# A change to a kernel

A Trainium2 kernel in Tile for eight cores. Each change is traced through the code before it is run; then its result is given, and at the end why.

## The reference

~~~python
import math
import jax, jax.numpy as jnp
from jax import lax
import numpy as np
D_MODEL = 2048
BATCH = 1
SEQ = 512
DEPTH = 1
CHUNK = 64
Q_BLOCK = 128
HEAD_DIM = 128
D_MIX = D_MODEL
D_SB = D_MIX // 2
D_CH = D_MIX - D_SB
N_HEADS_SB = D_SB // HEAD_DIM
N_HEADS_CH = D_CH // HEAD_DIM
LEFT_CHUNKS = 8
BAND = LEFT_CHUNKS + 1
REL_CLIP = 256
N_REL = REL_CLIP + CHUNK
D_IN = 4 * D_SB + 4 * D_CH
NORM_EPS = 1e-6
NEG_BIG = -1e30
kernel_name = "hybrid_stickbreak_chunkband_trunk"
def rms_norm(x, g):
    xf = x.astype(jnp.float32)
    y = xf * lax.rsqrt(jnp.mean(xf * xf, axis=-1, keepdims=True) + NORM_EPS)
    return (y * g.astype(jnp.float32)).astype(x.dtype)
def split_heads(t, n_heads):
    b, s, _ = t.shape
    return t.reshape(b, s, n_heads, HEAD_DIM).transpose(0, 2, 1, 3)
def merge_heads(t):
    b, h, s, d = t.shape
    return t.transpose(0, 2, 1, 3).reshape(b, s, h * d)
def stick_breaking_attention(q, k, v):
    seq = q.shape[2]
    scale = q.shape[-1] ** -0.5
    outs = []
    for blk in range(seq // Q_BLOCK):
        t0 = blk * Q_BLOCK
        t1 = t0 + Q_BLOCK
        qb = q[:, :, t0:t1]
        kb = k[:, :, :t1]
        vb = v[:, :, :t1]
        z = jnp.einsum('bhtd,bhsd->bhts', qb, kb).astype(jnp.float32) * scale
        t_idx = jnp.arange(t0, t1)[:, None]
        s_idx = jnp.arange(t1)[None, :]
        causal = s_idx < t_idx
        log_stay = jnp.where(causal, jax.nn.log_sigmoid(-z), 0.0)
        after = lax.cumsum(log_stay, axis=3, reverse=True) - log_stay
        w = jnp.where(causal, jnp.exp(jax.nn.log_sigmoid(z) + after), 0.0)
        outs.append(jnp.einsum('bhts,bhsd->bhtd', w.astype(v.dtype), vb))
    return jnp.concatenate(outs, axis=2)
def chunk_band_attention(q, k, v, q_gain, k_gain, rel_table):
    b, h, seq, d = q.shape
    nc = seq // CHUNK
    q = rms_norm(q, q_gain)
    k = rms_norm(k, k_gain)
    qc = q.reshape(b, h, nc, CHUNK, d)
    pad = ((0, 0), (0, 0), (LEFT_CHUNKS * CHUNK, 0), (0, 0))
    kc = jnp.pad(k, pad).reshape(b, h, nc + LEFT_CHUNKS, CHUNK, d)
    vc = jnp.pad(v, pad).reshape(b, h, nc + LEFT_CHUNKS, CHUNK, d)
    band_idx = jnp.arange(nc)[:, None] + jnp.arange(BAND)[None, :]
    kband = kc[:, :, band_idx].reshape(b, h, nc, BAND * CHUNK, d)
    vband = vc[:, :, band_idx].reshape(b, h, nc, BAND * CHUNK, d)
    scores = jnp.einsum('bhcid,bhcpd->bhcip', qc, kband).astype(jnp.float32) * (d ** -0.5)
    i_pos = np.arange(CHUNK)[:, None]
    p_pos = np.arange(BAND * CHUNK)[None, :]
    dist = LEFT_CHUNKS * CHUNK + i_pos - p_pos
    rel_idx = np.clip(dist, -(CHUNK - 1), REL_CLIP) + (CHUNK - 1)
    bias = rel_table.astype(jnp.float32)[:, rel_idx]
    scores = scores + bias[None, :, None]
    valid = jnp.repeat(band_idx >= LEFT_CHUNKS, CHUNK, axis=1)
    scores = jnp.where(valid[None, None, :, None, :], scores, NEG_BIG)
    probs = jax.nn.softmax(scores, axis=-1)
    out = jnp.einsum('bhcip,bhcpd->bhcid', probs.astype(v.dtype), vband)
    return out.reshape(b, h, seq, d)
def setup_float32(seed: int = 0) -> dict:
    key = jax.random.key(0)
    ks = jax.random.split(key, 8)
    x = jax.random.normal(ks[0], (BATCH, SEQ, D_MODEL), jnp.float32)
    norm_g = 1.0 + 0.02 * jax.random.normal(ks[1], (DEPTH, D_MODEL), jnp.float32)
    w_in = jax.random.normal(ks[2], (DEPTH, D_MODEL, D_IN), jnp.float32) * D_MODEL ** -0.5
    q_norm_g = 1.0 + 0.02 * jax.random.normal(ks[3], (DEPTH, HEAD_DIM), jnp.float32)
    k_norm_g = 1.0 + 0.02 * jax.random.normal(ks[4], (DEPTH, HEAD_DIM), jnp.float32)
    rel_bias = 0.1 * jax.random.normal(ks[5], (DEPTH, N_HEADS_CH, N_REL), jnp.float32)
    w_out = jax.random.normal(ks[6], (DEPTH, D_MIX, D_MODEL), jnp.float32) * D_MIX ** -0.5
    return {"x": x, "norm_g": norm_g, "w_in": w_in, "q_norm_g": q_norm_g,
            "k_norm_g": k_norm_g, "rel_bias": rel_bias, "w_out": w_out}
def reference_float32(x, norm_g, w_in, q_norm_g, k_norm_g, rel_bias, w_out):
    splits = np.cumsum([D_SB, D_SB, D_SB, D_SB, D_CH, D_CH, D_CH])
    for layer in range(DEPTH):
        h = rms_norm(x, norm_g[layer])
        proj = jnp.einsum('bsd,de->bse', h, w_in[layer])
        qa, ka, va, ga, qb, kb, vb, gb = jnp.split(proj, splits, axis=-1)
        ya = stick_breaking_attention(split_heads(qa, N_HEADS_SB),
                                      split_heads(ka, N_HEADS_SB),
                                      split_heads(va, N_HEADS_SB))
        yb = chunk_band_attention(split_heads(qb, N_HEADS_CH),
                                  split_heads(kb, N_HEADS_CH),
                                  split_heads(vb, N_HEADS_CH),
                                  q_norm_g[layer], k_norm_g[layer], rel_bias[layer])
        mixed = jnp.concatenate([merge_heads(ya) * jax.nn.silu(ga),
                                 merge_heads(yb) * jax.nn.silu(gb)], axis=-1)
        x = x + jnp.einsum('bse,ed->bsd', mixed, w_out[layer])
    return x
_drawn_inputs = setup_float32
def setup_float32(seed=0):
    import zlib
    import numpy as np
    out = dict(_drawn_inputs(seed))
    spreads = {}
    factors = {'norm_g': 6.422, 'q_norm_g': 8.0, 'k_norm_g': 8.0, 'rel_bias': 8.0}
    for name, (base, spread) in spreads.items():
        noise = np.random.default_rng([zlib.crc32(name.encode()), seed]).standard_normal(out[name].shape)
        drawn = base * np.exp(spread * noise) if base else spread * noise
        out[name] = __import__('jax').numpy.asarray(drawn.astype(out[name].dtype))
    for name, factor in factors.items():
        out[name] = (out[name] * factor).astype(out[name].dtype)
    return out
def setup_inputs():
    return {k: jnp.asarray(v).astype(jnp.bfloat16) for k, v in setup_float32(0).items()}
def reference(**inputs):
    out = reference_float32(**{k: v.astype(jnp.float32) for k, v in inputs.items()})
    return jax.tree.map(lambda v: v.astype(jnp.bfloat16), out)
~~~

## The kernel

This version passes the check below.

~~~python
import math
import concourse.bass as bass
from concourse import mybir
from concourse.libnrt import (
    PhysicalAddress,
    get_dma_mask_from_physical,
    logical_to_physical_core_id,
)
BF = mybir.dt.bfloat16
F32 = mybir.dt.float32
F32R = mybir.dt.float32r
ALU = mybir.AluOpType
ACT = mybir.ActivationFunctionType
AX = mybir.AxisListType
ENG = mybir.EngineType
ALL = [list(range(8))]
EPS = 1e-6
SCALE = 128 ** -0.5
NEG = -1e30
QA, KA, VA, GA, QB, KB, VB, GB = range(8)
XCH = [(256 * c, 256) for c in range(8)]
ZOFF = {0: 0, 1: 512, 3: 896, 2: 1024}
def input_shard_spec():
    mesh = ("core_a", "core_b", "hbm")
    return {"w_out": (None, None, mesh), "rel_bias": (None, mesh, None)}
def kernel(tc, ins, outs):
    nc = tc.nc
    x, w_in, w_out = ins["x"], ins["w_in"], ins["w_out"]
    out = outs[0]
    def order(later, earlier):
        tc.add_manual_dep(
            later.ins,
            earlier.ins.name,
            mybir.DependencyInfo(mybir.DependencyClass.NoSync, mybir.DependencyReason.DATA),
            reason="one accumulation bank",
        )
    with (
        tc.sbuf_pool(name="c", bufs=1) as P,
        tc.sbuf_pool(name="rot", bufs=4) as R,
        tc.psum_pool(name="acc", bufs=3) as PA,
        tc.psum_pool(name="tr", bufs=2) as PT,
        tc.psum_pool(name="zz", bufs=1) as PZ,
        tc.tile_pool(name="dram", bufs=1, space=bass.MemoryType.DRAM) as PD,
    ):
        def bank(name):
            return PA.tile([128, 512], F32, name=name, tag="bank")
        def small(name, dt=F32):
            return PT.tile([128, 512], dt, name=name, tag="tr")
        ones_b = P.tile([128, 512], BF, name="ones_b")
        nc.vector.memset(ones_b[:], 1.0)
        ident = P.tile([128, 128], BF, name="ident")
        nc.gpsimd.affine_select(out=ident[:], in_=ones_b[:, :128], pattern=[[1, 128]], compare_op=ALU.is_equal, fill=0.0, base=0, channel_multiplier=-1)
        vecs = P.tile([18, 128], BF, name="vecs")
        xs = P.tile([128, 4, 2048], BF, name="xs")
        xv = x[0].rearrange("(tb p) d -> p tb d", p=128)
        def load_x(eng, c):
            o, n = XCH[c]
            eng.dma_start(out=xs[:, :, o:o + n], in_=xv[:, :, o:o + n])
        load_x(nc.scalar, 0)
        nc.scalar.dma_start(out=vecs[0:16, :], in_=ins["norm_g"][0].rearrange("(k p) -> k p", p=128))
        nc.scalar.preload_act_table_set("natural_log_exp_and_others")
        pid = nc.sync.partition_id()
        wv = w_in[0].rearrange("(k p) (s h c) -> p k s h c", p=128, s=8, h=8)
        wa = [P.tile([128, 3, 128], BF, name=f"wa{k}") for k in range(16)]
        wb = {s: P.tile([128, 16, 128], BF, name=f"wb{s}") for s in (KB, QB, GA, GB, VB)}
        def load_wa(k):
            nc.sync.dma_start(out=wa[k][:], in_=wv[:, k, 0:3, bass.ds(pid, 1), :].rearrange("p s o c -> p s (o c)"))
        load_wa(0)
        load_wa(1)
        for c in range(1, 8):
            load_x(nc.sync, c)
            load_wa(2 * c)
            load_wa(2 * c + 1)
        for s in (KB, QB, GA, GB, VB):
            nc.sync.dma_start(out=wb[s][:], in_=wv[:, :, s, bass.ds(pid, 1), :].rearrange("p k o c -> p k (o c)"))
        wo = P.tile([128, 16, 256], BF, name="wo")
        nc.sync.dma_start(out=wo[:], in_=w_out[0].rearrange("(k p) n -> p k n", p=128))
        xres = P.tile([128, 4, 256], BF, name="xres")
        nc.sync.dma_start(
            out=xres[:],
            in_=x[0].rearrange("(tb p) (r n) -> p tb r n", p=128, r=8)[:, :, bass.ds(pid, 1), :].rearrange("p t o n -> p t (o n)"),
        )
        row = P.tile([1, 768], BF, name="row")
        nc.gpsimd.dma_start(out=row[:, 64:384], in_=ins["rel_bias"][0])
        nc.gpsimd.dma_start(out=vecs[16:17, :], in_=ins["q_norm_g"][:, :])
        nc.gpsimd.dma_start(out=vecs[17:18, :], in_=ins["k_norm_g"][:, :])
        neg_b = P.tile([128, 128], BF, name="neg_b")
        nc.vector.memset(neg_b[:], -1.0)
        zero_b = P.tile([128, 128], BF, name="zero_b")
        nc.vector.memset(zero_b[:], 0.0)
        cst = P.tile([128, 2], F32, name="cst")
        nc.vector.memset(cst[:, 0:1], EPS)
        nc.vector.memset(cst[:, 1:2], math.log(EPS))
        anti = P.tile([128, 128], BF, name="anti")
        nc.gpsimd.affine_select(out=anti[:], in_=ones_b[:, :128], pattern=[[1, 128]], compare_op=ALU.is_equal, fill=0.0, base=-127, channel_multiplier=1)
        tri = P.tile([128, 128], BF, name="tri")
        nc.gpsimd.affine_select(out=tri[:], in_=neg_b[:], pattern=[[-1, 128]], compare_op=ALU.is_gt, fill=0.0, base=0, channel_multiplier=1)
        causal = P.tile([128, 128], BF, name="causal")
        nc.gpsimd.affine_select(out=causal[:], in_=zero_b[:], pattern=[[1, 128]], compare_op=ALU.is_gt, fill=NEG, base=0, channel_multiplier=-1)
        ident_r = P.tile([128, 128], F32R, name="ident_r")
        nc.vector.tensor_copy(ident_r[:], ident[:])
        nc.gpsimd.tensor_copy(row[:, 0:64], row[:, 64:128])
        nc.gpsimd.tensor_copy(row[:, 384:768], row[:, 383:384].to_broadcast([1, 384]))
        ext = PD.tile([1, 768], BF, name="ext")
        nc.gpsimd.dma_start(out=ext[:], in_=row[:])
        hank = P.tile([128, 512], BF, name="hank")
        e = ext[:]
        nc.gpsimd.dma_start(out=hank[:], in_=bass.AP(e.tensor, e.offset, [[1, 128], [1, 512]]))
        nc.gpsimd.memset(hank[0:64, 0:64], NEG)
        recv_sb = [P.tile([128, 8, 256], BF, name=f"recv_sb{h}") for h in range(2)]
        recv_ch = [P.tile([128, 8, 256], BF, name=f"recv_ch{h}") for h in range(2)]
        fin = [P.tile([128, 7, 256], BF, name=f"fin{t}") for t in range(4)]
        with (
            tc.collective(replica_groups=ALL, shared_outs=[*(r[:] for r in recv_sb + recv_ch), *(f[:] for f in fin)], sems=8) as cc,
            tc.manual_schedule(engines={ENG.PE, ENG.Activation, ENG.DVE}),
        ):
            mm = nc.tensor.matmul
            warm = small("warm")
            for n in (512, 512, 512, 512, 256):
                mm(warm[:, :n], lhsT=ones_b[:, :128], rhs=ones_b[:, :n], start=True, stop=True)
            gcol = P.tile([128, 18], F32, name="gcol")
            gps = small("gps", BF)
            nc.tensor.transpose(gps[:, 0:16], vecs[0:16, :], ident[0:16, 0:16])
            nc.vector.tensor_copy(gcol[:, 0:16], gps[:, 0:16])
            xg = [P.tile([128, 512], BF, name=f"xg{k}") for k in range(16)]
            pa_ps = PZ.tile([128, 1536], F32, name="pa_ps", tag="z")
            ka_ps, qa_ps = (pa_ps[:, i * 512:(i + 1) * 512] for i in range(2))
            va_ps = bank("va_ps")
            def xpose(k):
                tp = small(f"tp{k}", BF)
                for tb in range(4):
                    nc.tensor.transpose(tp[:, tb * 128:(tb + 1) * 128], xs[:, tb, k * 128:(k + 1) * 128], ident[:])
                nc.vector.tensor_scalar(out=xg[k][:], in0=tp[:], scalar1=gcol[:, k:k + 1], scalar2=None, op0=ALU.mult)
            def proj_a(k):
                st, sp = k == 0, k == 15
                mm(ka_ps, lhsT=wa[k][:, KA, :], rhs=xg[k][:], start=st, stop=sp)
                mm(qa_ps, lhsT=wa[k][:, QA, :], rhs=xg[k][:], start=st, stop=sp)
                first = None
                for tb in range(4):
                    sl = slice(tb * 128, (tb + 1) * 128)
                    m = mm(va_ps[:, sl], lhsT=xg[k][:, sl], rhs=wa[k][:, VA, :], start=st and tb == 0, stop=sp, skip_group_check=True)
                    if st and tb:
                        order(m, first)
                    first = first or m
            ssq = P.tile([128, 4, 8], F32, name="ssq")
            for c, (o, n) in enumerate(XCH):
                for tb in range(4):
                    junk = R.tile([128, 512], BF, name=f"junk{c}_{tb}", tag="junk")
                    nc.scalar.activation(out=junk[:, :n], in_=xs[:, tb, o:o + n], func=ACT.Square, accum_out=ssq[:, tb, c:c + 1])
            for k in range(14):
                xpose(k)
                if k:
                    proj_a(k - 1)
            ms = P.tile([128, 4], F32, name="ms")
            nc.vector.tensor_reduce(out=ms[:], in_=ssq[:], axis=AX.X, op=ALU.add)
            lnv = P.tile([128, 4], F32, name="lnv")
            nc.scalar.activation(out=lnv[:], in_=ms[:], func=ACT.Ln, scale=1.0 / 2048, bias=cst[:, 0:1])
            xpose(14)
            lhi = P.tile([128, 4], F32R, name="lhi")
            nc.vector.tensor_copy(lhi[:], lnv[:])
            llo = P.tile([128, 4], F32R, name="llo")
            nc.vector.tensor_tensor(out=llo[:], in0=lnv[:], in1=lhi[:], op=ALU.subtract)
            rstd = P.tile([128, 4], F32, name="rstd")
            nc.scalar.activation(out=rstd[:], in_=lnv[:], func=ACT.Exp, scale=-0.5)
            proj_a(13)
            xpose(15)
            proj_a(14)
            rb_ps = small("rb_ps")
            first = None
            for tb in range(4):
                sl = slice(tb * 128, (tb + 1) * 128)
                for part in (lhi, llo):
                    m = mm(rb_ps[:, sl], lhsT=part[:, tb:tb + 1].to_broadcast([128, 128]), rhs=ident_r[:], start=first is None, stop=part is llo, skip_group_check=True)
                    if first is not None:
                        order(m, first)
                    first = m
            rstd_b = P.tile([128, 512], F32, name="rstd_b")
            nc.scalar.activation(out=rstd_b[:], in_=rb_ps[:], func=ACT.Exp, scale=-0.5)
            proj_a(15)
            acc = {}
            def proj_b(seg, ks):
                if seg not in acc:
                    acc[seg] = bank(f"acc{seg}")
                for k in ks:
                    mm(acc[seg][:], lhsT=wb[seg][:, k, :], rhs=xg[k][:], start=k == 0, stop=k == 15)
            gps2 = small("gps2", BF)
            nc.tensor.transpose(gps2[:, 0:18], vecs[:], ident[0:18, 0:18])
            ka = P.tile([128, 512], F32R, name="ka")
            nc.vector.tensor_tensor(out=ka[:], in0=ka_ps, in1=rstd_b[:], op=ALU.mult)
            qa = P.tile([128, 512], F32R, name="qa")
            nc.vector.scalar_tensor_tensor(out=qa[:], in0=qa_ps, scalar=SCALE, in1=rstd_b[:], op0=ALU.mult, op1=ALU.mult)
            va = P.tile([128, 4, 128], BF, name="va")
            for tb in range(4):
                nc.scalar.activation(out=va[:, tb, :], in_=va_ps[:, tb * 128:(tb + 1) * 128], func=ACT.Copy, scale=rstd[:, tb:tb + 1])
            eps_b = P.tile([128, 512], F32, name="eps_b")
            nc.scalar.activation(out=eps_b[:], in_=rb_ps[:], func=ACT.Exp, bias=cst[:, 1:2])
            nc.vector.tensor_scalar(out=gcol[:, 16:17], in0=gps2[:, 16:17], scalar1=SCALE, scalar2=None, op0=ALU.mult)
            nc.vector.tensor_copy(gcol[:, 17:18], gps2[:, 17:18])
            sq, ss, rr, nrm = {}, {}, {}, {}
            def hn_square(seg):
                sq[seg] = P.tile([128, 512], BF, name=f"sq{seg}")
                nc.scalar.activation(out=sq[seg][:], in_=acc[seg][:], func=ACT.Square)
            def hn_sum(seg):
                ss[seg] = small(f"ss{seg}")
                mm(ss[seg][:], lhsT=ones_b[:, :128], rhs=sq[seg][:], start=True, stop=True)
            def hn_mean(seg):
                rr[seg] = P.tile([128, 512], F32, name=f"rr{seg}")
                nc.vector.scalar_tensor_tensor(out=rr[seg][:], in0=ss[seg][:], scalar=1.0 / 128, in1=eps_b[:], op0=ALU.mult, op1=ALU.add)
            def hn_rsqrt(seg):
                nc.scalar.activation(out=rr[seg][:], in_=rr[seg][:], func=ACT.Ln)
                nc.scalar.activation(out=rr[seg][:], in_=rr[seg][:], func=ACT.Exp, scale=-0.5)
            def hn_scale(seg, col):
                nrm[seg] = P.tile([128, 512], F32R, name=f"n{seg}")
                nc.vector.scalar_tensor_tensor(out=nrm[seg][:], in0=acc[seg][:], scalar=gcol[:, col:col + 1], in1=rr[seg][:], op0=ALU.mult, op1=ALU.mult)
            gl, th, sg = {}, {}, {}
            def gate_scale(seg):
                gl[seg] = P.tile([128, 512], F32, name=f"gl{seg}")
                nc.vector.tensor_tensor(out=gl[seg][:], in0=acc[seg][:], in1=rstd_b[:], op=ALU.mult)
            def gate_tanh(seg):
                th[seg] = P.tile([128, 512], F32, name=f"th{seg}")
                nc.scalar.activation(out=th[seg][:], in_=gl[seg][:], func=ACT.Tanh, scale=0.5)
            def gate_mul(seg):
                sg[seg] = P.tile([128, 512], F32, name=f"sg{seg}")
                nc.vector.scalar_tensor_tensor(out=sg[seg][:], in0=th[seg][:], scalar=1.0, in1=gl[seg][:], op0=ALU.add, op1=ALU.mult)
            X, Y = slice(512, 1280), slice(0, 512)
            az = P.tile([128, 1280], F32, name="az")
            spt = P.tile([128, 1280], BF, name="spt")
            lst = P.tile([128, 1280], F32, name="lst")
            wt = P.tile([128, 1280], BF, name="wt")
            proj_b(KB, range(7))
            zt = PZ.tile([128, 1536], F32, name="zt", tag="z")
            for i in (3, 1, 2, 0):
                o, n = ZOFF[i], 512 - 128 * i
                mm(zt[:, o:o + n], lhsT=ka[:, i * 128:(i + 1) * 128], rhs=qa[:, i * 128:], start=True, stop=False, skip_group_check=True)
                mm(zt[:, o:o + 128], lhsT=ident[:], rhs=causal[:], start=False, stop=True, skip_group_check=True)
            for sl in (X, Y):
                nc.scalar.activation(out=az[:, sl], in_=zt[:, sl], func=ACT.Abs)
            for sl in (X, Y):
                nc.scalar.activation(out=az[:, sl], in_=az[:, sl], func=ACT.Exp, scale=-1.0)
            for sl in (X, Y):
                nc.scalar.activation(out=az[:, sl], in_=az[:, sl], func=ACT.Ln, bias=1.0)
                nc.vector.scalar_tensor_tensor(out=spt[:, sl], in0=zt[:, sl], scalar=0.0, in1=az[:, sl], op0=ALU.max, op1=ALU.add)
            proj_b(KB, range(7, 16))
            hn_square(KB)
            proj_b(QB, range(10))
            hn_sum(KB)
            for sl in (X, Y):
                nc.vector.scalar_tensor_tensor(out=lst[:, sl], in0=zt[:, sl], scalar=0.0, in1=az[:, sl], op0=ALU.min, op1=ALU.subtract)
            hn_mean(KB)
            proj_b(QB, range(10, 16))
            hn_square(QB)
            hn_rsqrt(KB)
            def after(i):
                o, n = ZOFF[i], 512 - 128 * i
                for j in range(i, 4):
                    oj = ZOFF[j]
                    mm(zt[:, o + (j - i) * 128:o + n], lhsT=(tri if j == i else neg_b)[:, :128], rhs=spt[:, oj:oj + 512 - 128 * j], start=j == i, stop=j == 3, skip_group_check=True)
            after(3)
            after(1)
            hn_sum(QB)
            hn_mean(QB)
            after(2)
            after(0)
            hn_scale(KB, 17)
            hn_rsqrt(QB)
            nc.vector.tensor_tensor(out=lst[:, X], in0=zt[:, X], in1=lst[:, X], op=ALU.add)
            hn_scale(QB, 16)
            nc.vector.tensor_tensor(out=lst[:, Y], in0=zt[:, Y], in1=lst[:, Y], op=ALU.add)
            nc.scalar.preload_act_table_set("exp_and_others")
            for sl in (X, Y):
                nc.scalar.activation(out=wt[:, sl], in_=lst[:, sl], func=ACT.Exp)
            proj_b(GA, range(10))
            kn, qn = nrm[KB], nrm[QB]
            s01, s2, s3 = small("s01"), small("s2"), bank("s3")
            sct = {0: s01[:, 0:128], 1: s01[:, 128:384], 2: s2[:, 0:384], 3: s3[:]}
            def scores(tb, prev=None):
                n, t = 128 * (tb + 1), sct[tb]
                m = mm(t, lhsT=qn[:, tb * 128:n], rhs=kn[:, :n], start=True, stop=False, skip_group_check=True)
                if prev is not None:
                    order(m, prev)
                for sb in range(tb + 1):
                    d = tb - sb
                    m = mm(t[:, sb * 128:(sb + 1) * 128], lhsT=hank[:, d * 128:(d + 1) * 128], rhs=anti[:], start=False, stop=sb == tb, skip_group_check=True)
                return m
            ps, nmax, den = {}, {}, {}
            def row_max(tb):
                nmax[tb] = P.tile([128, 1], F32, name=f"nmax{tb}")
                nc.vector.tensor_reduce(out=nmax[tb][:], in_=sct[tb], axis=AX.X, op=ALU.max, negate=True)
            def row_exp(tb):
                ps[tb] = P.tile([128, 128 * (tb + 1)], BF, name=f"p{tb}")
                den[tb] = P.tile([128, 1], F32, name=f"den{tb}")
                nc.scalar.activation(out=ps[tb][:], in_=sct[tb], func=ACT.Exp, bias=nmax[tb][:], accum_out=den[tb][:])
            def row_div(tb):
                nc.vector.reciprocal(den[tb][:], den[tb][:])
                nc.vector.tensor_scalar(out=ps[tb][:], in0=ps[tb][:], scalar1=den[tb][:], scalar2=None, op0=ALU.mult)
            scores(3)
            scores(2)
            scores(1, scores(0))
            for tb in (3, 2, 0, 1):
                row_max(tb)
            for tb in (3, 2, 0, 1):
                row_exp(tb)
            row_div(3)
            proj_b(GA, range(10, 15))
            ya = PZ.tile([128, 1536], F32, name="ya", tag="z")
            for i in range(4):
                mm(ya[:, i * 128:512], lhsT=va[:, i, :], rhs=wt[:, ZOFF[i]:ZOFF[i] + 512 - 128 * i], start=i == 0, stop=i == 3, skip_group_check=True)
            proj_b(GA, range(15, 16))
            gate_scale(GA)
            gate_tanh(GA)
            row_div(2)
            gate_mul(GA)
            proj_b(GB, range(0, 8))
            for h in range(2):
                sl = slice(h * 256, (h + 1) * 256)
                mixa = P.tile([128, 256], BF, name=f"mixa{h}")
                nc.vector.scalar_tensor_tensor(out=mixa[:], in0=ya[:, sl], scalar=0.5, in1=sg[GA][:, sl], op0=ALU.mult, op1=ALU.mult)
                cc.remote_dma_broadcast_einops(recv_sb[h][:], mixa[:], remote_sem=cc.sems[h], repeat="R p f -> S p R f")
                cc.wait_inc(cc.sems[h], 16, acquire=[recv_sb[h][:]])
            row_div(0)
            row_div(1)
            pT = {}
            def p_xpose(tb):
                tp = small(f"ptp{tb}", BF)
                n = 128 * (tb + 1)
                for sb in range(tb + 1):
                    nc.tensor.transpose(tp[:, sb * 128:(sb + 1) * 128], ps[tb][:, sb * 128:(sb + 1) * 128], ident[:])
                q = P.tile([128, n], BF, name=f"pT{tb}")
                nc.vector.tensor_copy(q[:], tp[:, :n])
                pT[tb] = q
            p_xpose(3)
            proj_b(GB, range(8, 10))
            p_xpose(2)
            proj_b(GB, range(10, 12))
            p_xpose(0)
            proj_b(GB, range(12, 14))
            p_xpose(1)
            proj_b(GB, range(14, 16))
            gate_scale(GB)
            gate_tanh(GB)
            gate_mul(GB)
            vb = [P.tile([128, 128], BF, name=f"vb{tb}") for tb in range(4)]
            def v_proj(tb):
                vps = bank(f"vb_ps{tb}")
                for k in range(16):
                    mm(vps[:, :128], lhsT=xg[k][:, tb * 128:(tb + 1) * 128], rhs=wb[VB][:, k, :], start=k == 0, stop=k == 15)
                nc.scalar.activation(out=vb[tb][:], in_=vps[:, :128], func=ACT.Copy, scale=rstd[:, tb:tb + 1])
            def mix_b(h):
                yps = small(f"yb_ps{h}")
                prev = None
                for tb in (2 * h, 2 * h + 1):
                    for sb in range(tb + 1):
                        o = tb % 2 * 128
                        m = mm(yps[:, o:o + 128], lhsT=vb[sb][:], rhs=pT[tb][:, sb * 128:(sb + 1) * 128], start=prev is None, stop=sb == tb, skip_group_check=True)
                        if prev is not None:
                            order(m, prev)
                        prev = m
                mb = P.tile([128, 256], BF, name=f"mb{h}")
                nc.vector.scalar_tensor_tensor(out=mb[:], in0=yps[:, :256], scalar=0.5, in1=sg[GB][:, h * 256:(h + 1) * 256], op0=ALU.mult, op1=ALU.mult)
                cc.remote_dma_broadcast_einops(recv_ch[h][:], mb[:], remote_sem=cc.sems[2 + h], repeat="R p f -> S p R f")
                cc.wait_inc(cc.sems[2 + h], 16, acquire=[recv_ch[h][:]])
            ops, ots = {}, []
            def out_a(tb):
                ops[tb] = bank(f"o_ps{tb}")
                o = tb % 2 * 128
                for r in range(8):
                    mm(ops[tb][:, :256], lhsT=recv_sb[tb // 2][:, r, o:o + 128], rhs=wo[:, r, :], start=r == 0, stop=False)
            def out_b(tb):
                o = tb % 2 * 128
                for r in range(8):
                    mm(ops[tb][:, :256], lhsT=recv_ch[tb // 2][:, r, o:o + 128], rhs=wo[:, 8 + r, :], start=False, stop=r == 7)
                ot = P.tile([128, 256], BF, name=f"ot{tb}")
                nc.vector.tensor_tensor(out=ot[:], in0=ops[tb][:, :256], in1=xres[:, tb, :], op=ALU.add)
                ots.append(ot)
            v_proj(0)
            v_proj(1)
            v_proj(2)
            mix_b(0)
            v_proj(3)
            out_a(0)
            mix_b(1)
            out_a(1)
            out_a(2)
            out_b(0)
            out_b(1)
            out_a(3)
            out_b(2)
            out_b(3)
            for arm in tc.SwitchCoreId([ENG.Pool], n=128):
                def phys(rank):
                    return logical_to_physical_core_id(arm.logical - arm.logical % 8 + rank, arm.node_id_4)
                me = arm.logical % 8
                dst = phys(0)
                if me:
                    pa = PhysicalAddress.from_phys(dst, node_id=arm.node_id_4)
                    for tb in range(4):
                        cc.remote_dma(
                            fin[tb][:, me - 1, :], ots[tb][:], remote_sem=cc.sems[4 + tb],
                            pid=pa.pnc, routing_id=pa.rid, dma_engine_mask=get_dma_mask_from_physical(phys(me), dst),
                        )
                else:
                    for tb in range(4):
                        inc = sum(bin(get_dma_mask_from_physical(phys(r), dst)).count("1") for r in range(1, 8))
                        cc.wait_inc(cc.sems[4 + tb], inc, acquire=[fin[tb][:]])
            with tc.If(pid == 0):
                for tb in range(4):
                    rows = slice(tb * 128, (tb + 1) * 128)
                    nc.sync.dma_start(out=out[0, rows, 0:256], in_=ots[tb][:])
                    nc.sync.dma_start(out=out[0, rows, 256:2048], in_=fin[tb][:].rearrange("p r n -> p (r n)"))
~~~

## The check

Each version is built for the chip and then run in the instruction-level simulator with its race detector on. The run must end, and the outputs must be finite and agree with the reference within bounds. A version can fail by a data race, a semaphore race, a deadlock, NaN or inf, wrong values, a read of memory that it has not written, or a refusal by the build. The simulator fills memory that was never written with NaN and refuses most reads of bytes that still belong to an earlier tile. Tile gives a tile its slot at its first write; tiles of one tag take their slots in the order in which the code first writes them, while other ready work may be reordered; a deadlock over slots is found when the kernel is built.

## Change 1, to the kernel above

~~~diff
--- before.py
+++ after.py
@@ -18,7 +18,7 @@
 SCALE = 128 ** -0.5
 NEG = -1e30
 QA, KA, VA, GA, QB, KB, VB, GB = range(8)
-XCH = [(256 * c, 256) for c in range(8)]
+XCH = [(256 * c, 256) for c in range(4)]
 ZOFF = {0: 0, 1: 512, 3: 896, 2: 1024}
 def input_shard_spec():
     mesh = ("core_a", "core_b", "hbm")
@@ -57,21 +57,34 @@
             o, n = XCH[c]
             eng.dma_start(out=xs[:, :, o:o + n], in_=xv[:, :, o:o + n])
         load_x(nc.scalar, 0)
+        load_x(nc.scalar, 1)
         nc.scalar.dma_start(out=vecs[0:16, :], in_=ins["norm_g"][0].rearrange("(k p) -> k p", p=128))
         nc.scalar.preload_act_table_set("natural_log_exp_and_others")
         pid = nc.sync.partition_id()
         wv = w_in[0].rearrange("(k p) (s h c) -> p k s h c", p=128, s=8, h=8)
-        wa = [P.tile([128, 3, 128], BF, name=f"wa{k}") for k in range(16)]
-        wb = {s: P.tile([128, 16, 128], BF, name=f"wb{s}") for s in (KB, QB, GA, GB, VB)}
+        wa = [P.tile([128, 4, 128], BF, name=f"wa{k}") for k in range(16)]
+        wb = {s: P.tile([128, 16, 128], BF, name=f"wb{s}") for s in (KB, QB, GB, VB)}
+        xo = P.tile([128, 4, 128], BF, name="xo")
         def load_wa(k):
-            nc.sync.dma_start(out=wa[k][:], in_=wv[:, k, 0:3, bass.ds(pid, 1), :].rearrange("p s o c -> p s (o c)"))
+            return nc.sync.dma_start(out=wa[k][:], in_=wv[:, k, 0:4, bass.ds(pid, 1), :].rearrange("p s o c -> p s (o c)"))
         load_wa(0)
+        nc.sync.dma_start(
+            out=xo[:],
+            in_=x[0].rearrange("(tb p) (k n) -> p tb k n", p=128, n=128)[:, :, bass.ds(pid + 8, 1), :].rearrange("p t o n -> p t (o n)"),
+        )
         load_wa(1)
-        for c in range(1, 8):
-            load_x(nc.sync, c)
-            load_wa(2 * c)
-            load_wa(2 * c + 1)
-        for s in (KB, QB, GA, GB, VB):
+        load_x(nc.sync, 2)
+        load_wa(2)
+        load_wa(3)
+        load_x(nc.sync, 3)
+        for k in range(4, 8):
+            load_wa(k)
+        held = load_wa(8)
+        for k in range(9, 16):
+            load_wa(k)
+        for k in range(0, 16, 4):
+            nc.sync.dma_start(out=wb[KB][:, k:k + 4, :], in_=wv[:, k:k + 4, KB, bass.ds(pid, 1), :].rearrange("p k o c -> p k (o c)"))
+        for s in (QB, GB, VB):
             nc.sync.dma_start(out=wb[s][:], in_=wv[:, :, s, bass.ds(pid, 1), :].rearrange("p k o c -> p k (o c)"))
         wo = P.tile([128, 16, 256], BF, name="wo")
         nc.sync.dma_start(out=wo[:], in_=w_out[0].rearrange("(k p) n -> p k n", p=128))
@@ -105,13 +118,13 @@
         nc.gpsimd.dma_start(out=ext[:], in_=row[:])
         hank = P.tile([128, 512], BF, name="hank")
         e = ext[:]
-        nc.gpsimd.dma_start(out=hank[:], in_=bass.AP(e.tensor, e.offset, [[1, 128], [1, 512]]))
-        nc.gpsimd.memset(hank[0:64, 0:64], NEG)
+        nc.sync.dma_start(out=hank[:], in_=bass.AP(e.tensor, e.offset, [[1, 128], [1, 512]]))
         recv_sb = [P.tile([128, 8, 256], BF, name=f"recv_sb{h}") for h in range(2)]
+        recv_x = P.tile([128, 8, 520], BF, name="recv_x")
         recv_ch = [P.tile([128, 8, 256], BF, name=f"recv_ch{h}") for h in range(2)]
         fin = [P.tile([128, 7, 256], BF, name=f"fin{t}") for t in range(4)]
         with (
-            tc.collective(replica_groups=ALL, shared_outs=[*(r[:] for r in recv_sb + recv_ch), *(f[:] for f in fin)], sems=8) as cc,
+            tc.collective(replica_groups=ALL, shared_outs=[recv_x[:], *(r[:] for r in recv_sb + recv_ch), *(f[:] for f in fin)], sems=9) as cc,
             tc.manual_schedule(engines={ENG.PE, ENG.Activation, ENG.DVE}),
         ):
             mm = nc.tensor.matmul
@@ -131,10 +144,12 @@
                 for tb in range(4):
                     nc.tensor.transpose(tp[:, tb * 128:(tb + 1) * 128], xs[:, tb, k * 128:(k + 1) * 128], ident[:])
                 nc.vector.tensor_scalar(out=xg[k][:], in0=tp[:], scalar1=gcol[:, k:k + 1], scalar2=None, op0=ALU.mult)
+            acc = {GA: bank("ga_ps")}
             def proj_a(k):
                 st, sp = k == 0, k == 15
                 mm(ka_ps, lhsT=wa[k][:, KA, :], rhs=xg[k][:], start=st, stop=sp)
                 mm(qa_ps, lhsT=wa[k][:, QA, :], rhs=xg[k][:], start=st, stop=sp)
+                mm(acc[GA][:], lhsT=wa[k][:, GA, :], rhs=xg[k][:], start=st, stop=sp)
                 first = None
                 for tb in range(4):
                     sl = slice(tb * 128, (tb + 1) * 128)
@@ -142,29 +157,51 @@
                     if st and tb:
                         order(m, first)
                     first = first or m
-            ssq = P.tile([128, 4, 8], F32, name="ssq")
-            for c, (o, n) in enumerate(XCH):
+            ssq = P.tile([128, 4, 4], F32, name="ssq")
+            xm = P.tile([128, 520], BF, name="xm")
+            ssm = xm[:, 512:520].bitcast(F32)
+            def squares(src, n, dst, name):
                 for tb in range(4):
-                    junk = R.tile([128, 512], BF, name=f"junk{c}_{tb}", tag="junk")
-                    nc.scalar.activation(out=junk[:, :n], in_=xs[:, tb, o:o + n], func=ACT.Square, accum_out=ssq[:, tb, c:c + 1])
-            for k in range(14):
+                    junk = R.tile([128, 256], BF, name=f"junk{name}_{tb}", tag="junk")
+                    nc.scalar.activation(out=junk[:, :n], in_=src[:, tb, :], func=ACT.Square, accum_out=dst[:, tb:tb + 1])
+            for c in (0, 1, None, 2, 3):
+                if c is None:
+                    squares(xo[:], 128, ssm, "o")
+                else:
+                    o, n = XCH[c]
+                    squares(xs[:, :, o:o + n], n, ssq[:, :, c], c)
+            xpose(0)
+            xpose(1)
+            proj_a(0)
+            tpo = small("tpo", BF)
+            for tb in range(4):
+                nc.tensor.transpose(tpo[:, tb * 128:(tb + 1) * 128], xo[:, tb, :], ident[:])
+            own = nc.vector.tensor_copy(xm[:, :512], tpo[:])
+            tc.add_manual_dep(
+                held.ins, own.ins.name, mybir.DependencyInfo(mybir.DependencyClass.Sync, mybir.DependencyReason.SCHED_ONLY), reason="the broadcast's turn on the queues"
+            )
+            cc.remote_dma_broadcast_einops(recv_x[:], xm[:], remote_sem=cc.sems[8], repeat="R p f -> S p R f")
+            cc.wait_inc(cc.sems[8], 16, acquire=[recv_x[:]])
+            for k in range(2, 8):
                 xpose(k)
-                if k:
-                    proj_a(k - 1)
-            ms = P.tile([128, 4], F32, name="ms")
-            nc.vector.tensor_reduce(out=ms[:], in_=ssq[:], axis=AX.X, op=ALU.add)
+                proj_a(k - 1)
+            proj_a(7)
+            for r in range(8):
+                nc.vector.tensor_scalar(out=xg[8 + r][:], in0=recv_x[:, r, :512], scalar1=gcol[:, 8 + r:9 + r], scalar2=None, op0=ALU.mult)
+            ms = P.tile([128, 2, 4], F32, name="ms")
+            nc.vector.tensor_reduce(out=ms[:, 0, :], in_=ssq[:], axis=AX.X, op=ALU.add)
+            nc.vector.tensor_reduce(out=ms[:, 1, :], in_=recv_x[:, :, 512:520].bitcast(F32).rearrange("p r t -> p t r"), axis=AX.X, op=ALU.add)
+            nc.vector.tensor_tensor(out=ms[:, 0, :], in0=ms[:, 0, :], in1=ms[:, 1, :], op=ALU.add)
             lnv = P.tile([128, 4], F32, name="lnv")
-            nc.scalar.activation(out=lnv[:], in_=ms[:], func=ACT.Ln, scale=1.0 / 2048, bias=cst[:, 0:1])
-            xpose(14)
+            nc.scalar.activation(out=lnv[:], in_=ms[:, 0, :], func=ACT.Ln, scale=1.0 / 2048, bias=cst[:, 0:1])
+            rstd = P.tile([128, 4], F32, name="rstd")
+            nc.scalar.activation(out=rstd[:], in_=lnv[:], func=ACT.Exp, scale=-0.5)
             lhi = P.tile([128, 4], F32R, name="lhi")
             nc.vector.tensor_copy(lhi[:], lnv[:])
             llo = P.tile([128, 4], F32R, name="llo")
             nc.vector.tensor_tensor(out=llo[:], in0=lnv[:], in1=lhi[:], op=ALU.subtract)
-            rstd = P.tile([128, 4], F32, name="rstd")
-            nc.scalar.activation(out=rstd[:], in_=lnv[:], func=ACT.Exp, scale=-0.5)
-            proj_a(13)
-            xpose(15)
-            proj_a(14)
+            for k in range(8, 13):
+                proj_a(k)
             rb_ps = small("rb_ps")
             first = None
             for tb in range(4):
@@ -176,15 +213,20 @@
                     first = m
             rstd_b = P.tile([128, 512], F32, name="rstd_b")
             nc.scalar.activation(out=rstd_b[:], in_=rb_ps[:], func=ACT.Exp, scale=-0.5)
-            proj_a(15)
-            acc = {}
+            gps2 = small("gps2", BF)
+            nc.tensor.transpose(gps2[:, 0:18], vecs[:], ident[0:18, 0:18])
+            nc.vector.tensor_scalar(out=gcol[:, 16:17], in0=gps2[:, 16:17], scalar1=SCALE, scalar2=None, op0=ALU.mult)
+            nc.vector.tensor_copy(gcol[:, 17:18], gps2[:, 17:18])
+            nc.vector.memset(hank[0:64, 0:64], NEG)
+            eps_b = P.tile([128, 512], F32, name="eps_b")
+            nc.scalar.activation(out=eps_b[:], in_=rb_ps[:], func=ACT.Exp, bias=cst[:, 1:2])
+            for k in range(13, 16):
+                proj_a(k)
             def proj_b(seg, ks):
                 if seg not in acc:
                     acc[seg] = bank(f"acc{seg}")
                 for k in ks:
                     mm(acc[seg][:], lhsT=wb[seg][:, k, :], rhs=xg[k][:], start=k == 0, stop=k == 15)
-            gps2 = small("gps2", BF)
-            nc.tensor.transpose(gps2[:, 0:18], vecs[:], ident[0:18, 0:18])
             ka = P.tile([128, 512], F32R, name="ka")
             nc.vector.tensor_tensor(out=ka[:], in0=ka_ps, in1=rstd_b[:], op=ALU.mult)
             qa = P.tile([128, 512], F32R, name="qa")
@@ -192,10 +234,6 @@
             va = P.tile([128, 4, 128], BF, name="va")
             for tb in range(4):
                 nc.scalar.activation(out=va[:, tb, :], in_=va_ps[:, tb * 128:(tb + 1) * 128], func=ACT.Copy, scale=rstd[:, tb:tb + 1])
-            eps_b = P.tile([128, 512], F32, name="eps_b")
-            nc.scalar.activation(out=eps_b[:], in_=rb_ps[:], func=ACT.Exp, bias=cst[:, 1:2])
-            nc.vector.tensor_scalar(out=gcol[:, 16:17], in0=gps2[:, 16:17], scalar1=SCALE, scalar2=None, op0=ALU.mult)
-            nc.vector.tensor_copy(gcol[:, 17:18], gps2[:, 17:18])
             sq, ss, rr, nrm = {}, {}, {}, {}
             def hn_square(seg):
                 sq[seg] = P.tile([128, 512], BF, name=f"sq{seg}")
@@ -227,7 +265,7 @@
             spt = P.tile([128, 1280], BF, name="spt")
             lst = P.tile([128, 1280], F32, name="lst")
             wt = P.tile([128, 1280], BF, name="wt")
-            proj_b(KB, range(7))
+            proj_b(KB, range(5))
             zt = PZ.tile([128, 1536], F32, name="zt", tag="z")
             for i in (3, 1, 2, 0):
                 o, n = ZOFF[i], 512 - 128 * i
@@ -239,37 +277,42 @@
                 nc.scalar.activation(out=az[:, sl], in_=az[:, sl], func=ACT.Exp, scale=-1.0)
             for sl in (X, Y):
                 nc.scalar.activation(out=az[:, sl], in_=az[:, sl], func=ACT.Ln, bias=1.0)
+            gate_scale(GA)
+            proj_b(KB, range(5, 16))
+            for sl in (X, Y):
                 nc.vector.scalar_tensor_tensor(out=spt[:, sl], in0=zt[:, sl], scalar=0.0, in1=az[:, sl], op0=ALU.max, op1=ALU.add)
-            proj_b(KB, range(7, 16))
+            for sl in (X, Y):
+                nc.vector.scalar_tensor_tensor(out=lst[:, sl], in0=zt[:, sl], scalar=0.0, in1=az[:, sl], op0=ALU.min, op1=ALU.subtract)
             hn_square(KB)
-            proj_b(QB, range(10))
+            proj_b(QB, range(8))
             hn_sum(KB)
-            for sl in (X, Y):
-                nc.vector.scalar_tensor_tensor(out=lst[:, sl], in0=zt[:, sl], scalar=0.0, in1=az[:, sl], op0=ALU.min, op1=ALU.subtract)
             hn_mean(KB)
-            proj_b(QB, range(10, 16))
-            hn_square(QB)
             hn_rsqrt(KB)
-            def after(i):
+            hn_scale(KB, 17)
+            proj_b(QB, range(8, 13))
+            for i in (3, 1, 2, 0):
                 o, n = ZOFF[i], 512 - 128 * i
                 for j in range(i, 4):
                     oj = ZOFF[j]
                     mm(zt[:, o + (j - i) * 128:o + n], lhsT=(tri if j == i else neg_b)[:, :128], rhs=spt[:, oj:oj + 512 - 128 * j], start=j == i, stop=j == 3, skip_group_check=True)
-            after(3)
-            after(1)
+            proj_b(QB, range(13, 16))
+            for sl in (X, Y):
+                nc.vector.tensor_tensor(out=lst[:, sl], in0=zt[:, sl], in1=lst[:, sl], op=ALU.add)
+            hn_square(QB)
+            for sl in (X, Y):
+                nc.scalar.activation(out=wt[:, sl], in_=lst[:, sl], func=ACT.Exp)
+            proj_b(GB, range(3))
             hn_sum(QB)
             hn_mean(QB)
-            after(2)
-            after(0)
-            hn_scale(KB, 17)
             hn_rsqrt(QB)
-            nc.vector.tensor_tensor(out=lst[:, X], in0=zt[:, X], in1=lst[:, X], op=ALU.add)
             hn_scale(QB, 16)
-            nc.vector.tensor_tensor(out=lst[:, Y], in0=zt[:, Y], in1=lst[:, Y], op=ALU.add)
             nc.scalar.preload_act_table_set("exp_and_others")
-            for sl in (X, Y):
-                nc.scalar.activation(out=wt[:, sl], in_=lst[:, sl], func=ACT.Exp)
-            proj_b(GA, range(10))
+            gate_tanh(GA)
+            proj_b(GB, range(3, 9))
+            ya = PZ.tile([128, 1536], F32, name="ya", tag="z")
+            for i in range(4):
+                mm(ya[:, i * 128:512], lhsT=va[:, i, :], rhs=wt[:, ZOFF[i]:ZOFF[i] + 512 - 128 * i], start=i == 0, stop=i == 3, skip_group_check=True)
+            proj_b(GB, range(9, 13))
             kn, qn = nrm[KB], nrm[QB]
             s01, s2, s3 = small("s01"), small("s2"), bank("s3")
             sct = {0: s01[:, 0:128], 1: s01[:, 128:384], 2: s2[:, 0:384], 3: s3[:]}
@@ -293,32 +336,24 @@
             def row_div(tb):
                 nc.vector.reciprocal(den[tb][:], den[tb][:])
                 nc.vector.tensor_scalar(out=ps[tb][:], in0=ps[tb][:], scalar1=den[tb][:], scalar2=None, op0=ALU.mult)
+            scores(1, scores(0))
+            scores(2)
             scores(3)
-            scores(2)
-            scores(1, scores(0))
-            for tb in (3, 2, 0, 1):
+            for tb in (1, 0, 2, 3):
                 row_max(tb)
-            for tb in (3, 2, 0, 1):
+            for tb in (1, 0, 2, 3):
                 row_exp(tb)
-            row_div(3)
-            proj_b(GA, range(10, 15))
-            ya = PZ.tile([128, 1536], F32, name="ya", tag="z")
-            for i in range(4):
-                mm(ya[:, i * 128:512], lhsT=va[:, i, :], rhs=wt[:, ZOFF[i]:ZOFF[i] + 512 - 128 * i], start=i == 0, stop=i == 3, skip_group_check=True)
-            proj_b(GA, range(15, 16))
-            gate_scale(GA)
-            gate_tanh(GA)
-            row_div(2)
             gate_mul(GA)
-            proj_b(GB, range(0, 8))
+            proj_b(GB, range(13, 16))
             for h in range(2):
                 sl = slice(h * 256, (h + 1) * 256)
                 mixa = P.tile([128, 256], BF, name=f"mixa{h}")
                 nc.vector.scalar_tensor_tensor(out=mixa[:], in0=ya[:, sl], scalar=0.5, in1=sg[GA][:, sl], op0=ALU.mult, op1=ALU.mult)
                 cc.remote_dma_broadcast_einops(recv_sb[h][:], mixa[:], remote_sem=cc.sems[h], repeat="R p f -> S p R f")
                 cc.wait_inc(cc.sems[h], 16, acquire=[recv_sb[h][:]])
+            row_div(1)
             row_div(0)
-            row_div(1)
+            gate_scale(GB)
             pT = {}
             def p_xpose(tb):
                 tp = small(f"ptp{tb}", BF)
@@ -328,17 +363,6 @@
                 q = P.tile([128, n], BF, name=f"pT{tb}")
                 nc.vector.tensor_copy(q[:], tp[:, :n])
                 pT[tb] = q
-            p_xpose(3)
-            proj_b(GB, range(8, 10))
-            p_xpose(2)
-            proj_b(GB, range(10, 12))
-            p_xpose(0)
-            proj_b(GB, range(12, 14))
-            p_xpose(1)
-            proj_b(GB, range(14, 16))
-            gate_scale(GB)
-            gate_tanh(GB)
-            gate_mul(GB)
             vb = [P.tile([128, 128], BF, name=f"vb{tb}") for tb in range(4)]
             def v_proj(tb):
                 vps = bank(f"vb_ps{tb}")
@@ -373,8 +397,16 @@
                 nc.vector.tensor_tensor(out=ot[:], in0=ops[tb][:, :256], in1=xres[:, tb, :], op=ALU.add)
                 ots.append(ot)
             v_proj(0)
+            gate_tanh(GB)
             v_proj(1)
+            p_xpose(1)
+            p_xpose(0)
+            row_div(2)
+            row_div(3)
+            gate_mul(GB)
             v_proj(2)
+            p_xpose(2)
+            p_xpose(3)
             mix_b(0)
             v_proj(3)
             out_a(0)
~~~

### Trace

1. Hunks, in order.
 - `XCH` shrinks to four chunks, so `xs` is filled for columns 0..1023 only.
 - Chunk 1 moves to the scalar queue. `wa` widens to four segments, `wb` loses GA, `xo` is new, and the `wa` loads are re-sequenced with `held = load_wa(8)`. KB loads in four pieces.
 - `hank` is loaded from sync, and its Pool memset is removed.
 - `recv_x` [128,8,520] is new, with `sems=9`.
 - `acc = {GA: bank("ga_ps")}` joins `proj_a`. `ssq` becomes [128,4,4]; `xm` and `ssm` are new.
 - There is a new broadcast on `cc.sems[8]`, `xg[8..15]` come from `recv_x`, and `ms` is [128,2,4].
 - `gps2`, `eps_b`, the hank memset, the gates, `ya`, the scores, the row operations and `p_xpose` are moved.

2. Does every `xg[k]` still have a writer? `xpose(0)`, `xpose(1)` and `range(2, 8)` give `xpose(0..7)`, which read `xs` columns up to 7*128+127 = 1023. The chunks end at 256*3+256 = 1024, so the unloaded half is never read. `xg[8+r]`, r = 0..7, comes from `recv_x[:, r, :512]` with `gcol[:, 8+r]`. Rank r sends x block `pid + 8`, so slot r holds block 8+r. `ds(pid+8,1)` spans 8..15 of 16. The indices agree.

3. `proj_a` trips: 0, then k=2 runs 1, k=5 runs 4, k=7 runs 6, then 7, 8..12, 13..15. Each runs once, with start at 0 and stop at 15. `wa[k][:, GA, :]` uses index 3 of the four loaded segments.

4. Sum of squares. `squares` receives `ssq[:, :, c]` ([128,4]) and writes `dst[:, tb:tb+1]`, filling all 16 entries. For "o", `ssm` is bytes 1024..1039 of `xm`, four F32, 4-byte aligned. `recv_x[:, :, 512:520].bitcast(F32)` is [128,8,4] with row pitch 1040 bytes, a multiple of 4; rearranged to [128,4,8] it reduces over r into [128,4]. Adding both halves covers 1024 + 8*128 = 2048 columns, matching `1.0 / 2048`. The reductions are F32 to F32.

5. Does carrying F32 bits through a bf16 DMA do harm? A low half may spell a bf16 NaN, with odds near 1/256 per word. The DMA is a same-dtype copy, so bits move unchanged, and the only reader of those columns uses the F32 view. The `tensor_scalar` reads stop at 512. Values stay right. Whether a finiteness test applies to a DMA's typed view is not in the printed lines; this remains a small open risk.

6. Is `xm` complete before it is sent? `own` writes :512 on DVE, and the four ACT accumulators write 512:520. The broadcast reads `xm[:]`, so both are producers of one tile and Tile orders them. `cc.wait_inc(cc.sems[8], 16, acquire=[recv_x[:]])` precedes every DVE read of `recv_x`. Index 8 is inside `sems=9` and has this one user; the constant 16 is that of the other all-core broadcasts, which have the same 128-partition, eight-copy shape.

7. Does `held` close a cycle? It depends on `own`, which is traced later. `own` needs `tpo`, hence `xo`, `ident`, and on PE `xpose(0)`, `xpose(1)`, `proj_a(0)`: chunk 0 (scalar queue), `gcol` from `vecs` (scalar queue) and `wa[0]`. All of these are ahead of `held` on sync or elsewhere. DVE before `own` has memsets, `ident_r`, the gcol copy and two `xg` writes; none needs `wa[8]`. PE needs `wa[8]` only at `proj_a(8)`. The edge points backwards through time nowhere.

8. Cross-core waiting: the data of each core's send depends only on its own loads, so no core waits for a peer's data before sending. Pool's wait blocks only later Pool work; the `row`, `ext` and mask work needs nothing from it.

9. `hank`: the sync DMA reads `ext`, written by a Pool-queue DMA. The Trainium skill's DMA page says a dependent DMA must wait on the first one's completion semaphore, whatever the queue; the AP is built on `e.tensor`, the same tile, so Tile has the edge to wait on. `nc.vector.memset(hank[0:64, 0:64], NEG)` is a write after that DMA and before the `scores` reads. The sync queue ahead of `hank` depends at most on `own`, an earlier DVE instruction, so the DVE wait ends.

10. Tag "bank", three slots, first writes: ga_ps, va_ps, accKB, accQB, accGB, s3, vb_ps0... QB needs va_ps gone: the four `va` ACT copies precede anything dependent on QB. GB needs ga_ps: `gate_scale(GA)` is on DVE before `spt`. s3 needs accKB: `hn_scale(KB, 17)` precedes it. vb_ps0 takes accQB's slot after `hn_scale(QB)`; vb_ps1 takes GB's or s3's after `gate_scale(GB)` or `row_exp(3)`. None waits on later PE work.

11. Tag "tr", two slots: warm, gps, tp0, tp1, tpo, tp2..tp7, rb_ps, gps2, ssKB, ssQB, s01, s2, ptp1, ptp0, ptp2, ptp3, yb_ps0, yb_ps1. rb_ps is freed by `eps_b` and gps2 by the two gcol copies, all before `hn_sum(KB)`. s01 and s2 follow `hn_mean` of KB and QB. ptp1 follows row_exp(1),(0), and ptp0 follows row_exp(2). ptp2 waits for pT1's copy and for `row_div(2)`, which follows pT0's copy on DVE; `gate_mul(GB)` before pT2's copy waits for the tanh that follows vb0's copy on ACT. There is no loop.

12. Tag "z": `zt` follows the `ka` and `qa` reads. `ya` is written after `GB` 3..8 and needs the final `lst` adds, which need only the `after` matmuls. `wt` follows those adds.

13. PE/ACT/DVE crossings in the middle: `hn_sum(KB)` waits for ACT square, which waits for KB 15; `hn_mean`, `hn_rsqrt`, `hn_scale` then run in that order. The `zt` accumulation overwrites bytes read by `spt` and `lst`, both traced earlier, so these are ordered. In bank 1, group 3 ends before group 1's start; the PSUM page says a start clears bits, not data, so columns 896..1023 survive. `scores(0)` then `scores(1)` share a bank the same way, complete one after the other.

14. Activation tables: `wt` Exp and QB's Ln/Exp now run under the natural-log-and-exp set, which holds both. `gate_tanh(GA)` follows the `exp_and_others` preload; the later Exp, Tanh and Copy fit that set.

15. Tail: `mix_b(0)` needs vb0, vb1, pT0, pT1 and sg[GB], all traced before it. `mix_b(1)` needs pT2, pT3 and vb3, also before. SBUF gains about 12 KiB (`recv_x` 8.1, `xo` 1, `xm` 1) while GA's move is neutral, and junk shrinks by 2 KiB; the rough total stays well under the limit.

16. Weighing: no certain fault was found. The riskiest new access is the DVE read of `recv_x`, closed by `cc.wait_inc(cc.sems[8], 16, acquire=[recv_x[:]])`. The residual risks are the F32 bits sent as bf16 and the builder's treatment of the `held` edge. The version is expected to pass.

Verdict before the run: it passes the check (chance of passing: 77 in 100).

### Result

The version produced NaN or inf.

~~~text
concourse.bass_interp.WorkerFailure: Worker process crashed during simulation: 1 (exit code 1), 3 (exit code 1)
Worker 1 raised bass_rust.NonfiniteError: xm_245 has 1 nan elements, 0.0015024038461538462%
(The other workers' errors are in this exception's `raised`, and on stderr.)
~~~

## Trying a fix

Step 5 left this open. `xm_245` is the bf16 tile `xm` that the broadcast reads, and 1 of its 128*520 = 66560 elements is 0.0015024 %: half of an F32 sum in `ssm`. The sent tile needs a type in which every element is finite.

~~~diff
--- before.py
+++ after.py
@@ -121,5 +121,5 @@
         nc.sync.dma_start(out=hank[:], in_=bass.AP(e.tensor, e.offset, [[1, 128], [1, 512]]))
         recv_sb = [P.tile([128, 8, 256], BF, name=f"recv_sb{h}") for h in range(2)]
-        recv_x = P.tile([128, 8, 520], BF, name="recv_x")
+        recv_x = P.tile([128, 8, 260], F32, name="recv_x")
         recv_ch = [P.tile([128, 8, 256], BF, name=f"recv_ch{h}") for h in range(2)]
         fin = [P.tile([128, 7, 256], BF, name=f"fin{t}") for t in range(4)]
@@ -159,6 +159,6 @@
                     first = first or m
             ssq = P.tile([128, 4, 4], F32, name="ssq")
-            xm = P.tile([128, 520], BF, name="xm")
-            ssm = xm[:, 512:520].bitcast(F32)
+            xm = P.tile([128, 260], F32, name="xm")
+            ssm = xm[:, 256:260]
             def squares(src, n, dst, name):
                 for tb in range(4):
@@ -177,5 +177,5 @@
             for tb in range(4):
                 nc.tensor.transpose(tpo[:, tb * 128:(tb + 1) * 128], xo[:, tb, :], ident[:])
-            own = nc.vector.tensor_copy(xm[:, :512], tpo[:])
+            own = nc.vector.tensor_copy(xm[:, 0:256].bitcast(BF), tpo[:])
             tc.add_manual_dep(
                 held.ins, own.ins.name, mybir.DependencyInfo(mybir.DependencyClass.Sync, mybir.DependencyReason.SCHED_ONLY), reason="the broadcast's turn on the queues"
@@ -188,8 +188,8 @@
             proj_a(7)
             for r in range(8):
-                nc.vector.tensor_scalar(out=xg[8 + r][:], in0=recv_x[:, r, :512], scalar1=gcol[:, 8 + r:9 + r], scalar2=None, op0=ALU.mult)
+                nc.vector.tensor_scalar(out=xg[8 + r][:], in0=recv_x[:, r, 0:256].bitcast(BF), scalar1=gcol[:, 8 + r:9 + r], scalar2=None, op0=ALU.mult)
             ms = P.tile([128, 2, 4], F32, name="ms")
             nc.vector.tensor_reduce(out=ms[:, 0, :], in_=ssq[:], axis=AX.X, op=ALU.add)
-            nc.vector.tensor_reduce(out=ms[:, 1, :], in_=recv_x[:, :, 512:520].bitcast(F32).rearrange("p r t -> p t r"), axis=AX.X, op=ALU.add)
+            nc.vector.tensor_reduce(out=ms[:, 1, :], in_=recv_x[:, :, 256:260].rearrange("p r t -> p t r"), axis=AX.X, op=ALU.add)
             nc.vector.tensor_tensor(out=ms[:, 0, :], in0=ms[:, 0, :], in1=ms[:, 1, :], op=ALU.add)
             lnv = P.tile([128, 4], F32, name="lnv")
~~~

As F32, the sums are finite, and each word holding two x values takes its exponent from the upper finite bf16, so no word is NaN or inf. Row bytes stay 1040 and the bf16 views see the same data. The new risks are a bf16 view of an F32 tile as an output and as a 3-D slice, and a fault in the reordered later part that the early stop hid. Passing is likely. Chance of passing: 83 in 100.

The patched version passed the check.

The run confirms that F32 tiles with bf16 views build and give outputs within the bounds; the patched version was not run on a chip. The patch moves the same 1040 bytes per row with the same contents, so it only quiets the check. It adds no order and gives up no part of the change. `recv_x`, the other place with the same typing, was retyped too; no run tested that hunk alone.

## Why change 1 failed

The rule that decides the case comes from the run: the simulator counted the elements of `xm` as bf16, which is both its declared dtype and that of the view `xm[:]`, and tested them for finiteness in that type. The access that trips it is likely the read of `xm[:]` in `remote_dma_broadcast_einops`. Before the change, the sums of squares stayed in the F32 tile `ssq` and no float32 word was sent as bf16.

The objection is the simulator's alone, and on a chip change 1 would move these bits unharmed: the Trainium skill's DMA page gives memcpy as an SDMA's default operation, and both readers of `recv_x` used the right view.

The trace in hindsight. Step 5 found the exact place and gave odds near 1/256 per word, then stopped at "a small open risk". A half-word spells a bf16 NaN for 254 of 65536 patterns. If those bits are uniform, 128 × 4 = 512 words give about two per core and sixteen on eight, so a finiteness test on the typed view would almost surely fire. The check's own wording, NaN or inf as a failure, called for that product. Step 16 repeated the risk and still forecast a pass.

Step 8 is false in "Pool's wait blocks only later Pool work": `cc.wait_inc` without `block_collective=True` executes nothing and holds no engine; later accesses to the acquired `recv_x` wait for the count. Step 6's conclusion about the DVE reads survives on that ground.

Step 15 overcounts: 8320 + 1024 + 1040 bytes is about 10.1 KiB, not 12, before the 2 KiB saved on junk.

To carry over. When a change packs float32 words into a bf16 tile that is then sent, count the low halves that can spell a bf16 NaN over the whole tile and all cores, because the simulator tests the source of a broadcast such as this one for finiteness in the dtype of the view through which it is read, and the send reads `xm[:]`, without a bitcast, as bf16, although the words in those columns were float32. Declaring the tile F32 and viewing the finite bf16 part through a bitcast avoids that objection.
